# A change to a kernel

A Trainium2 kernel in raw Bass. Each change is traced through the code before it is run; then its result is given, and at the end why.

## The inputs

From the reference program:

~~~python
D_MODEL = 1024
BATCH = 1
SEQ = 512
DEPTH = 2
N_A = DEPTH // 2
N_B = DEPTH - N_A
N_META = 16
POOL_WINDOWS = (2, 4, 8, 16)
N_POOL_GROUPS = len(POOL_WINDOWS)
POOL_GROUP_DIM = D_MODEL // N_POOL_GROUPS
MAX_WINDOW = max(POOL_WINDOWS)
N_HEADS = 8
QK_NOPE_DIM = 128
QK_ROPE_DIM = 64
V_HEAD_DIM = 128
Q_LORA_RANK = 384
KV_LORA_RANK = 256
ROPE_THETA = 10000.0
ATTN_SCALE = (QK_NOPE_DIM + QK_ROPE_DIM) ** -0.5
Q_BLOCK = 128
N_EXPERT_GROUPS = 4
EXPERTS_PER_GROUP = 8
N_EXPERTS = N_EXPERT_GROUPS * EXPERTS_PER_GROUP
TOP_K_IN_GROUP = 2
D_EXPERT = 256
MOE_GROUP_ROWS = 256
RMS_EPS = 1e-6
NEG_INF = -1e30
RG_WIDTH = D_MODEL // 2
RG_BLOCKS = 8
RG_BLOCK = RG_WIDTH // RG_BLOCKS
CONV_WIDTH = 4
RG_C = 8.0
GLA_HEADS = 4
GLA_VDIM = D_MODEL // 2
GLA_KDIM = GLA_VDIM // 2
GLA_HK = GLA_KDIM // GLA_HEADS
GLA_HV = GLA_VDIM // GLA_HEADS
GLA_LOWRANK = 16
GLA_GATE_TAU = 16.0
GLA_CHUNK = 64
EVEN_IN = 2 * RG_WIDTH + 2 * GLA_KDIM + 2 * GLA_VDIM + GLA_LOWRANK
def setup_inputs(seed=0):
    out = dict(first_inputs(seed))
    for name, value in second_inputs(seed + 1).items():
        if name != "x":
            out[name + "_2"] = value
    return out
def setup_inputs(seed=0):
    import zlib
    import numpy as np
    out = dict(_drawn_inputs(seed))
    spreads = {}
    factors = {'b_norm': 5.401,
     'b_q_norm': 5.091,
     'kv_norm': 3.217,
     'kv_lat_norm': 3.559,
     'router_g_bias': 4.789,
     'ev_conv_b_2': 3.733,
     'ev_rg_ba_2': 64.0,
     'ev_rg_bx_2': 35.915,
     'ev_gla_w_up_2': 3.919,
     'ev_gla_b_up_2': 8.0,
     'ev_gla_norm_g_2': 6.846,
     'od_b_f_2': 38.208,
     'od_q_norm_g_2': 8.0,
     'od_k_norm_g_2': 8.0,
     'mlp_b1_2': 4.284,
     'mlp_b2_2': 2.949}
    for name, (base, spread) in spreads.items():
        noise = np.random.default_rng([zlib.crc32(name.encode()), seed]).standard_normal(out[name].shape)
        drawn = base * np.exp(spread * noise) if base else spread * noise
        out[name] = __import__('jax').numpy.asarray(drawn.astype(out[name].dtype))
    for name, factor in factors.items():
        out[name] = (out[name] * factor).astype(out[name].dtype)
    return out
~~~

## The kernel

This version passes the check below. Parts that the changes do not touch are left out, as marked.

~~~python
import concourse.bass as bass
from concourse import mybir
from contextlib import ExitStack
F32 = mybir.dt.float32
F32R = mybir.dt.float32r
I32 = mybir.dt.int32
ALU = mybir.AluOpType
ACT = mybir.ActivationFunctionType
AX = mybir.AxisListType
P = 128
D = 1024
DK = D // P
SEQ, META = 512, 16
XT = SEQ // P
KEYS = SEQ + META
# ... lines 16 to 18 left out
HALF = 512
# ... lines 20 to 26 left out
HEADS, NOPE, ROPE, VD = 8, 128, 64, 128
QR, KVR = 384, 256
MLA_SCALE = (NOPE + ROPE) ** -0.5
# ... lines 30 to 35 left out
    def step(self, *label, by=1):
        self.n += by
        if label:
            self.mark(*label)
        return self.sem, by
# ... lines 41 to 56 left out
        self.A, self.V, self.T, self.G, self.S = (
            self.counter(n) for n in ("scalar_done", "vector_done", "tensor_done", "gpsimd_done", "sync_done"))
# ... lines 59 to 62 left out
    def after(self, *label, i=None, lag=0):
        if label not in self.marks:
            assert not self.marks.get("complete"), label
            return self.A.sem, 1
        key, n, loop = self.marks[label]
        p = self.counter(key)
        if i is None:
            return p.sem, n
        k = self.marks.get(loop, 0)
        return p.sem, n - lag * k + i * k
    def at(self, name, shape, offset, dtype=F32):
        size = 4
        for s in shape[1:]:
            size *= s
        assert offset % 32 == 0 and offset + size <= self.nc.sbuf_usable_end, (name, offset, size)
        self.end = offset + (size + 31) // 32 * 32
        return self.nc.alloc_sbuf_tensor_at(name, shape, dtype, offset=offset)
# ... lines 80 to 103 left out
def const(k, name, rows=P):
    at, w = _C[name]
    return k.CONST[0:rows, at:at + w]
def param(k, name, i=0, n=None, rows=P):
    at, w = _R[name]
# ... lines 109 to 111 left out
def flat(k, a, b, rows=P):
    return k.PS[0:rows, :, :].rearrange("p a b -> p (a b)")[:, a:b]
# ... lines 114 to 158 left out
def norm_scalar(k, act, name, tiles, mode):
# ... lines 160 to 166 left out
    for t in tiles if mode else []:
        c0, w = tile_col(t)
        for half in range(2):
# ... lines 170 to 173 left out
            if mode == "pair":
                act.activation(k.XH[:, rows, c0:c0 + w], src[:, :, 0:w], ACT.Copy).then_inc(
                    *k.A.step(name, "hi", t, half))
            elif mode == "pool":
                c0, w = (2 * META + t * P, P) if t < XT else (META, META)
                act.activation(k.XP[:, rows, c0:c0 + w], src[:, :, 0:w], ACT.Copy).then_inc(
                    *k.A.step(name, "out", t, half))
            else:
                if t >= 2:
                    act.wait_ge(*k.after(name, "logits", t - 2))
                act.activation(k.XF[:, t % 2, rows, :], src, ACT.Copy).then_inc(*k.A.step(name, "out", t, half))
def norm_vector(k, dve, name, tiles, mode, gain):
# ... lines 186 to 190 left out
    def lows(t):
        c0, w = tile_col(t)
        for half in range(2):
# ... lines 194 to 196 left out
            dve.wait_ge(*k.after(name, "hi", t, half))
            dve.tensor_tensor(k.XL[:, rows, c0:c0 + w], src[:, :, 0:w], k.XH[:, rows, c0:c0 + w].bitcast(F32),
                              ALU.subtract).then_inc(*k.V.step(name, "out", t, half))
    for t in tiles:
        if t >= 2:
            dve.wait_ge(*k.after(name, "turned", t - 2, 1))
# ... lines 203 to 211 left out
def norm_tensor(k, pe, name, tiles):
    for t in tiles:
        pe.wait_ge(*k.after(name, "xn", t))
        for half in range(2):
# ... lines 216 to 221 left out
            mm.then_inc(*k.T.step(name, "turned", t, half))
# ... lines 223 to 227 left out
def pool_gpsimd(k, pool):
    load_counts(k, pool)
    pool.memset(k.XP[:, :, 0:META], 0.0).then_inc(*k.G.step())
    pool.memset(k.PA[:, :, :], 0.0).then_inc(*k.G.step())
    pool.memset(k.PB[:, :, :], 0.0).then_inc(*k.G.step("pads"))
def pool_scalar(k, act):
    norm_scalar(k, act, "pool", range(XT + 1), "pool")
    split_high(k, act, LOOK)
    for g in range(4):
        act.wait_ge(*k.after("pooled", g))
        act.activation(k.XH[:, 2 * g:2 * g + 2, 0:SEQ], k.PL[:, :, META:KEYS], ACT.Copy).then_inc(*k.A.step())
        act.activation(k.XH[:, 2 * g:2 * g + 2, SEQ:KEYS], k.PL[:, :, 0:META], ACT.Copy).then_inc(
            *k.A.step("pool hi", g))
def pool_vector(k, dve):
# ... lines 242 to 246 left out
    for g in range(4):
# ... lines 248 to 250 left out
        for level in range(g + 1):
# ... lines 252 to 254 left out
            dve.tensor_tensor(nxt[:, :, META:META + KEYS], cur[:, :, META:META + KEYS],
                              cur[:, :, META - d:META - d + KEYS], ALU.add).then_inc(*k.V.step())
# ... lines 257 to 259 left out
        dve.tensor_tensor(out[:, :, META:META + KEYS], cur[:, :, META:META + KEYS],
                          k.RC[:, g:g + 1, :].to_broadcast([P, 2, KEYS]), ALU.mult).then_inc(*k.V.step())
        dve.wait_ge(*k.V.now())
        if g:
            dve.wait_ge(*k.after("pool hi", g - 1))
# ... lines 265 to 267 left out
        dve.wait_ge(*k.after("pool hi", g))
# ... lines 269 to 273 left out
    for t in range(XT + 1):
        n = tile_col(t)[1]
        for half in range(2):
# ... lines 277 to 283 left out
            dve.tensor_tensor(k.H[0:n, t, cols], k.H[0:n, t, cols], k.TMP[0:n, 0, :], ALU.add).then_inc(*k.V.step())
# ... lines 285 to 309 left out
        mm = pe.matmul(k.PS[:, 4, t * w:(t + 1) * w], k.XF[:, t % 2, j, :], k.WR[:, j, :], start=(j == 0), stop=(j == DK - 1))
# ... lines 311 to 318 left out
        mm = pe.matmul(out, const(k, "upper"), k.PICK[:, t, :], start=(t == 0), stop=True)
    for t in range(T):
        mm = pe.matmul(k.PS[:, 6, 0:NE], const(k, "ones"), k.PICK[:, t, :], start=(t == 0), stop=(t == T - 1))
    mm.then_inc(*k.T.step("ranked", L))
def route_scalar(k, act, L, T):
    norm_scalar(k, act, f"route{L}", range(T), "router")
    act.wait_ge(*k.after("group logits", L))
    act.activation(k.EG[:, 0:T, :], k.DG[:, 0:T, :], ACT.Exp).then_inc(*k.A.step("group exp", L))
    act.wait_ge(*k.after("gap", L))
    act.activation(k.E2[:, 0:T], k.GAP[:, 0:T], ACT.Exp).then_inc(*k.A.step("gap exp", L))
# ... lines 329 to 336 left out
def route_vector(k, dve, L, T):
# ... lines 338 to 340 left out
    V = k.V
# ... lines 342 to 345 left out
    at, _ = _R["rbias"]
    bias = k.PARAM[:, at + L * w:at + (L + 1) * w].unsqueeze(1).to_broadcast([P, T, w])
    dve.tensor_tensor(lg, k.PS[:, 4, 0:T * w].rearrange("p (t w) -> p t w", t=T), bias, ALU.add).then_inc(*V.step())
# ... lines 349 to 357 left out
    at, _ = _C["rev"]
# ... lines 359 to 366 left out
    for n, hit in enumerate((k.HIT1[:, 0:T, :], k.HIT2[:, 0:T, :])):
        top = k.RM[:, 2 + n, 0:T]
        dve.wait_ge(*V.now())
        dve.tensor_reduce(top, le, AX.X, ALU.max).then_inc(*V.step())
        dve.wait_ge(*V.now())
        dve.tensor_tensor(hit, le, bc(top, NE), ALU.is_equal).then_inc(*V.step())
# ... lines 373 to 378 left out
    at, _ = _C["valid"]
# ... lines 380 to 392 left out
    cnt, nb, end = k.CNT[:, 0, :], k.CNT[:, 1, :], k.CNT[:, 2, :]
# ... lines 394 to 400 left out
    dve.tensor_tensor_scan(end, const(k, "ones")[:, 0:NE], nb, 0.0, ALU.mult, ALU.add).then_inc(*V.step())
# ... lines 402 to 417 left out
    at, _ = _C["absent"]
# ... lines 419 to 425 left out
    at, _ = _C["blocks"]
# ... lines 427 to 480 left out
def loop_high(k, act, c0, q, i):
# ... lines 482 to 487 left out
    act.activation(k.WH[s % SPLIT_SLOTS][:, :], k.RAW[(c0 + q) % RAW_SLOTS][:, :], ACT.Copy).then_inc(*k.A.step("high", c0 + q))
def loop_low(k, dve, c0, q, i):
# ... lines 490 to 493 left out
    dve.wait_ge(*k.after("high", c0 + q, i=i, lag=0))
# ... lines 495 to 499 left out
def loop_pair(k, pe, c0, q, i):
    lag = 1 if q < LOOK else 0
    pe.wait_ge(*k.after("high", c0 + q, i=i, lag=lag))
# ... lines 503 to 505 left out
def moe_tensor(k, pe, L, c0):
    s0 = k.SPLIT_NO[c0]
    T = k.T
    pe.wait_ge(*k.after("moe prologue high", L))
    pe.wait_ge(*k.after("moe prologue low", L))
    with pe.Fori(0, NBLK // BODY) as i:
        T.enter(i)
        def turn(j):
            pe.wait_ge(*k.after("gathered", L, j, i=i, lag=0 if j else 1))
            pe.wait_ge(*k.after("moe x lo", L, (j - 1) % BODY, i=i, lag=0 if j else 1))
            for f in range(DK):
                mm = pe.transpose(flat(k, f * P, f * P + P), k.XG[:, j % 2, f * P:(f + 1) * P], const(k, "ident"))
                if f == 3:
                    mm.then_inc(*T.step("moe turned", L, j, 0))
            mm.then_inc(*T.step("moe turned", L, j, 1))
        for j in range(BODY):
# ... lines 522 to 540 left out
            mm.then_inc(*T.step("hidden turned", L, j))
# ... lines 542 to 554 left out
def moe_scalar(k, act, L, c0):
    A = k.A
    split_high(k, act, c0 - 1)
    act.wait_ge(*k.after("used", k.SPLIT_NO[c0] - 1))
    for q in range(LOOK):
        act.wait_ge(*k.after("raw", c0 + q, i=0))
        s = (k.SPLIT_NO[c0] + q) % SPLIT_SLOTS
        act.activation(k.WH[s][:, :], k.RAW[(c0 + q) % RAW_SLOTS][:, :], ACT.Copy).then_inc(*A.step("moe prologue high", L))
    with act.Fori(0, NBLK // BODY) as i:
        A.enter(i)
        def x_high(j):
            for half in range(2):
                act.wait_ge(*k.after("moe turned", L, j, half, i=i))
                act.wait_ge(*k.after("gate up", L, (j - 1) % BODY, i=i, lag=0 if j else 1))
                act.activation(k.XGH[:, 4 * half:4 * half + 4, :].rearrange("p a b -> p (a b)"), k.PS[:, half, :],
                               ACT.Copy).then_inc(*A.step("moe x hi", L, j, half))
        x_high(0)
        for j in range(BODY):
# ... lines 573 to 580 left out
            act.wait_ge(*k.after("hidden turned", L, j, i=i))
            act.wait_ge(*k.after("down", L, (j - 1) % BODY, **prev))
            act.activation(k.HTH[:, :, :].rearrange("p a b -> p (a b)"), k.PS[:, 3, 0:DE], ACT.Copy).then_inc(
# ... lines 584 to 587 left out
            act.activation(k.YB[:, j % 2, 0:HALF], k.PS[:, 4, :], ACT.Copy).then_inc(*A.step("moe y", L, j, 0))
# ... lines 589 to 592 left out
def moe_vector(k, dve, L, c0):
    V = k.V
    split_low(k, dve, c0 - 1)
    dve.wait_ge(*k.after("moe prologue high", L))
# ... lines 597 to 602 left out
    with dve.Fori(0, NBLK // BODY) as i:
        V.enter(i)
        def x_low(j):
            for half in range(2):
                dve.wait_ge(*k.after("moe x hi", L, j, half, i=i))
# ... lines 608 to 611 left out
        for j in range(BODY):
# ... lines 613 to 616 left out
            dve.wait_ge(*k.after("hidden turned", L, (j - 1) % BODY, **prev))
# ... lines 618 to 620 left out
            dve.wait_ge(*k.after("hidden hi", L, j, i=i))
# ... lines 622 to 627 left out
            dve.tensor_copy(k.YB[:, j % 2, HALF:D], k.PS[:, 5, :]).then_inc(*V.step("moe y", L, j, 1))
# ... lines 629 to 636 left out
def moe_gpsimd(k, pool, L, c0):
# ... lines 638 to 653 left out
    if L == 0:
        for n, p in enumerate(xg[1:] + ys):
            pool.dma_start(k.PRIME[:, n, :], k.dram["const"][:, 0:8]).then_inc(*p.step(by=16))
    gather(0, 0)
    with pool.Fori(0, NBLK // BODY) as i:
        for p in xg + ys + [G]:
            p.enter(i)
        for j in range(BODY):
            pool.wait_ge(*k.after("moe turned", L, (j - 1) % BODY, 1, i=i, lag=0 if j else 1))
# ... lines 663 to 691 left out
def high(k, act, dst, src, *label):
    act.activation(dst, src, ACT.Copy).then_inc(*k.A.step(*label))
def low(k, dve, dst, src, hi, *label):
    dve.tensor_tensor(dst, src, hi.bitcast(F32), ALU.subtract).then_inc(*k.V.step(*label))
# ... lines 696 to 713 left out
    at, _ = _C[name]
    h = ROPE // 2
    return k.CONST[:, at + t0 * h:at + (t0 + nt) * h].rearrange("p (t f) -> p t f", t=nt)
def latent_tensor(k, pe, *_):
# ... lines 718 to 734 left out
    pe.wait_ge(*k.after("c normed"))
    pe.wait_ge(*k.after("k turned by position"))
    for t in range(XT + 1):
# ... lines 738 to 744 left out
        pe.transpose(k.PS[:, b, 2 * P:2 * P + n], k.KRD[0:n, t, :], k.CONST[0:n, 0:n]).then_inc(*k.T.step("ck turned", t))
# ... lines 746 to 781 left out
def latent_scalar(k, act, *_):
# ... lines 783 to 786 left out
    for t in range(XT + 1):
        n = tile_col(t)[1]
        act.wait_ge(*k.after("c", t))
        act.activation(k.CB[0:n, t, :], k.PS[0:n, 4 + t % 4, 0:CWID], ACT.Copy).then_inc(*k.A.step("c copied", t))
# ... lines 791 to 794 left out
    act.activation(k.RT[:, 0:XT + 1], k.SS[:, 0:XT + 1], ACT.Sqrt, scale=1.0 / KVR, bias=const(k, "eps")).then_inc(
        *k.A.step("c root"))
    split_high(k, act, c + 3)
    for t in range(XT + 1):
        c0, n = tile_col(t)
        act.wait_ge(*k.after("ck turned", t))
        src = k.PS[:, t % 4, 0:2 * P].rearrange("p (a c) -> p a c", a=2)[:, :, 0:n]
        high(k, act, k.CKH[:, :, c0:c0 + n], src, "ck hi", t)
        act.activation(k.KR[:, c0:c0 + n], k.PS[:, t % 4, 2 * P:2 * P + n], ACT.Copy).then_inc(*k.A.step("kr", t))
    for r in range(2 * HEADS + 2 * (XT + 1)):
        if r == 2 * HEADS:
            split_high(k, act, c + 3 + LOOK)
        if r % 2 == 0:
            dst, src = kv_place(k, r)
            act.wait_ge(*k.after("kv", r))
            act.activation(dst, src, ACT.Copy).then_inc(*k.A.step("kv out", r))
def latent_vector(k, dve, *_):
# ... lines 812 to 814 left out
    for t in range(XT + 1):
        dve.wait_ge(*k.after("latent", "turned", t, 1))
# ... lines 817 to 821 left out
    for t in range(XT + 1):
        dve.scalar_tensor_tensor(out=k.CN[:, t, :], in0=k.CB[:, t, 0:KVR], scalar=k.RS[:, t:t + 1], in1=param(k, "kvrow"),
                                 op0=ALU.mult, op1=ALU.mult).then_inc(*k.V.step("c normed"))
# ... lines 825 to 827 left out
    dve.tensor_copy(k.KRD[:, :, ROPE:P], k.KRD[:, :, 0:ROPE]).then_inc(*k.V.step("k turned by position"))
# ... lines 829 to 841 left out
def query_tensor(k, pe, *_):
# ... lines 843 to 856 left out
    for t in range(XT):
        pe.wait_ge(*k.after("cq normed", t))
        for f in range(3):
            mm = pe.transpose(k.PS[:, t, f * P:(f + 1) * P], k.CQN[:, t, f * P:(f + 1) * P], const(k, "ident"))
        mm.then_inc(*k.T.step("cq turned", t))
    wh, wl = chunk_pair(k, pe, c + 2)
    for t in range(XT):
        pe.wait_ge(*k.after("cq lo", t))
        for f in range(3):
            w = slice(f * HALF, f * HALF + HALF)
# ... lines 867 to 870 left out
    for t in range(XT):
        pe.wait_ge(*k.after("qr rotated", t))
        for f in range(4):
            mm = pe.transpose(k.PS[:, t, f * P:(f + 1) * P], k.QRB[:, t % 2, f * P:(f + 1) * P], const(k, "ident"))
        mm.then_inc(*k.T.step("qr turned", t))
# ... lines 876 to 887 left out
def query_scalar(k, act, *_):
# ... lines 889 to 896 left out
    act.activation(k.RT[:, 0:XT], k.SS[:, 0:XT], ACT.Sqrt, scale=1.0 / QR, bias=const(k, "eps")).then_inc(*k.A.step("cq root"))
    split_high(k, act, c + 3)
    for t in range(XT):
        act.wait_ge(*k.after("cq turned", t))
        high(k, act, k.CQH[:, :, t * P:(t + 1) * P], k.PS[:, t, 0:QR].rearrange("p (a c) -> p a c", a=3), "cq hi", t)
    for t in range(XT):
        act.wait_ge(*k.after("qr turned", t))
        act.activation(k.QRT[:, :, t * P:(t + 1) * P], k.PS[:, t, :].rearrange("p (a c) -> p a c", a=4), ACT.Copy).then_inc(
            *k.A.step("qr out", t))
    split_high(k, act, c + 4)
    for h in range(HEADS):
# ... lines 908 to 910 left out
        act.activation(k.QN[:, h, :], k.PS[:, 4 + h % 4, :], ACT.Copy).then_inc(*k.A.step("qn out", h))
def query_vector(k, dve, *_):
# ... lines 913 to 919 left out
    for t in range(XT):
        dve.scalar_tensor_tensor(out=k.CQN[:, t, :], in0=k.PS[:, 4 + t, 0:QR], scalar=k.RS[:, t:t + 1], in1=param(k, "qrow"),
                                 op0=ALU.mult, op1=ALU.mult).then_inc(*k.V.step("cq normed", t))
    split_low(k, dve, c + 3)
    for t in range(XT):
        dve.wait_ge(*k.after("cq hi", t))
        cols = slice(t * P, (t + 1) * P)
        low(k, dve, k.CQL[:, :, cols], k.PS[:, t, 0:QR].rearrange("p (a c) -> p a c", a=3), k.CQH[:, :, cols], "cq lo", t)
    for t in range(XT):
        dve.wait_ge(*k.after("qr", t))
        if t >= 2:
            dve.wait_ge(*k.after("qr turned", t - 2))
# ... lines 932 to 939 left out
def mla_span(u):
    h, i = divmod(u, XT)
    a = (2 * (u % 2)) * HALF + HALF - P * (i + 1)
    return h, i, a, P * (i + 1) + META
UNITS = HEADS * XT
def attend_tensor(k, pe, *_):
    def scores(u):
        h, i, a, n = mla_span(u)
        if u >= 2:
            pe.wait_ge(*k.after("prob", u - 2))
        q, keys = slice(i * P, (i + 1) * P), slice(0, (i + 1) * P)
        r = slice(64 * (h % 2), 64 * (h % 2) + 64)
        out = flat(k, a, a + n - META)
        pe.matmul(out, k.QN[:, h, q], k.KT[:, h, keys], start=True, stop=False)
        pe.matmul(out, k.QRT[r, h // 2, q], k.KR[r, keys], start=False, stop=False)
        pe.matmul(flat(k, a + n - META - P, a + n - META), const(k, "ident"), const(k, "future"), start=False, stop=True)
# ... lines 956 to 970 stand in the diff
            pe.wait_ge(*k.after("o lo", u - 2))
# ... lines 972 to 1004 stand in the diff
        h, i, a, n = mla_span(u)
        dve.wait_ge(*k.after("scores", u))
        if u >= 2:
            dve.wait_ge(*k.after("prob", u - 2))
        dve.wait_ge(*V.now())
        dve.tensor_reduce(k.TOP[:, u % 2:u % 2 + 1], flat(k, a, a + n), AX.X, ALU.max).then_inc(*V.step())
# ... lines 1011 to 1033 stand in the diff
            wh, wl = chunk_pair(k, pe, c + 2 * half + q)
            for t in range(XT):
                for f in range(4):
                    w = slice(f * HALF, f * HALF + HALF)
                    mm = products(pe, k.PS[:, 4 * half + t, :], ah[:, 4 * q + f, t * P:(t + 1) * P],
                                  al[:, 4 * q + f, t * P:(t + 1) * P], wh[:, w], wl[:, w],
# ... lines 1040 to 1045 left out
def attout_tensor(k, pe):
    rows_tensor(k, pe, "att rows", k.FIRST[("attout",)], k.OTH, k.OTL)
def attout_scalar(k, act):
    split_high(k, act, k.FIRST[("attout",)] + 3)
def attout_vector(k, dve):
    split_low(k, dve, k.FIRST[("attout",)] + 3)
    for half in range(2):
        for t in range(XT):
            dve.wait_ge(*k.after("att rows", half, t))
            cols = slice(half * HALF, half * HALF + HALF)
            dve.tensor_tensor(k.H[:, t, cols], k.H[:, t, cols], k.PS[:, 4 * half + t, :], ALU.add).then_inc(*k.V.step())
def last_scalar(k, act):
    norm_scalar(k, act, "last", range(XT), None)
def last_vector(k, dve):
# ... lines 1060 to 1063 left out
    for t in range(XT):
        dve.scalar_tensor_tensor(out=k.H[:, t, :], in0=k.H[:, t, :], scalar=k.RS[:, t:t + 1], in1=row(k, "final"),
# ... lines 1066 to 1068 left out
def ada_scalar(k, act, s):
# ... lines 1070 to 1072 left out
    for f in range(DK):
# ... lines 1074 to 1076 left out
        high(k, act, k.XH[:, f, 0:SEQ], k.UT[:, f % 2, :], "u hi", s, f)
def ada_vector(k, dve, s):
# ... lines 1079 to 1082 left out
    for q in range(2 * DK):
        f, half = divmod(q, 2)
# ... lines 1085 to 1097 left out
    at, _ = _R["adab"]
# ... lines 1099 to 1104 left out
    dve.scalar_tensor_tensor(out=g, in0=flat(k, 2 * HALF, 4 * HALF), scalar=1.0, in1=g, op0=ALU.add, op1=ALU.add).then_inc(
        *k.V.step())
    dve.wait_ge(*k.V.now())
    for f in range(DK):
        def u(f):
            dve.wait_ge(*k.after("x turned", s, f))
# ... lines 1111 to 1116 left out
        if f + 1 < DK:
            if f >= 1:
                dve.wait_ge(*k.after("u hi", s, f - 1))
            u(f + 1)
        dve.wait_ge(*k.after("u hi", s, f))
        low(k, dve, k.XL[:, f, 0:SEQ], k.UT[:, f % 2, :], k.XH[:, f, 0:SEQ], "u lo", s, f)
def ada_tensor(k, pe, s):
# ... lines 1124 to 1126 left out
    for m in range(2 * DK):
        pe.matmul(k.PS[:, 0, m:m + 1], k.ACC[:, m * P:(m + 1) * P], const(k, "ones")[:, 0:1], start=True, stop=True)
    for half in range(2):
        mm = pe.matmul(k.PS[:, 2 + half, :], const(k, "ones"), k.ACC[:, 2 * D + half * HALF:2 * D + (half + 1) * HALF],
# ... lines 1131 to 1134 left out
def turn_x(k, pe, s, f):
    if f >= 4:
        pe.wait_ge(*k.after("u", s, f - 4))
    for t in range(XT):
        mm = pe.transpose(k.PS[:, 4 + f % 4, t * P:(t + 1) * P], k.H[:, t, f * P:(f + 1) * P], const(k, "ident"))
    mm.then_inc(*k.T.step("x turned", s, f))
def residual(k, dve, half, t, y, s, n):
    cols = slice(half * HALF, half * HALF + HALF)
# ... lines 1143 to 1146 left out
    dve.scalar_tensor_tensor(out=k.H[:, t, cols], in0=k.H[:, t, cols], scalar=ALPHA, in1=tmp,
                             op0=ALU.mult, op1=ALU.add).then_inc(*k.V.step())
def layernorm_vector(k, dve, s):
    V = k.V
    k.V.mark("row done", f"gate{s}")
    for t in range(XT):
        for half in range(2):
            dve.bn_stats(k.BN[:, t, 6 * half:6 * half + 6], k.H[:, t, half * HALF:(half + 1) * HALF]).then_inc(*V.step())
# ... lines 1155 to 1163 left out
    for t in range(XT):
        dve.tensor_scalar(k.H[:, t, :], k.H[:, t, :], k.MV[:, t, 0:1], k.RS[:, t:t + 1], ALU.subtract, ALU.mult).then_inc(*V.step())
        dve.wait_ge(*V.now())
        dve.tensor_tensor(k.H[:, t, :], k.H[:, t, :], row(k, f"lng{s}"), ALU.mult).then_inc(*V.step())
        dve.wait_ge(*V.now())
        dve.tensor_tensor(k.H[:, t, :], k.H[:, t, :], row(k, f"lnb{s}"), ALU.add).then_inc(*V.step())
    V.mark("row done", f"lng{s}")
    V.mark("row done", f"lnb{s}")
def layernorm_scalar(k, act, s):
    act.wait_ge(*k.after("moments", s))
    act.activation(k.RT[:, 0:XT], k.MV[:, :, 1:2].rearrange("p t o -> p (t o)"), ACT.Sqrt, bias=const(k, "lneps")).then_inc(
# ... lines 1175 to 1202 left out
        mm = products(pe, k.PS[0:16, 0, :], wh[:, w], wl[:, w], k.XH[:, f, 0:SEQ], k.XL[:, f, 0:SEQ], f == 0, f == DK - 1)
    mm.then_inc(*k.T.step("used", k.SPLIT_NO[c + 10]))
    k.T.mark("ev z")
def even_in_scalar(k, act):
    c = k.FIRST[("even_in",)]
    split_high(k, act, c + LOOK)
    for m in range(EVT):
# ... lines 1210 to 1213 left out
        if m < 4:
            dst, f, scale = k.XR[:, m, 3:3 + SEQ], ACT.Copy, 1.0
        elif m < 8:
            dst, f, scale = k.YR[:, m - 4, :], ACT.Gelu_apprx_tanh, 1.0
        elif m < 10:
            dst, f, scale = k.GQ[:, m - 8, :], ACT.Copy, 0.125
        elif m < 12:
            dst, f, scale = k.GK[:, m - 10, :], ACT.Copy, 1.0
        else:
            dst, f, scale = k.GS[:, m - 12, :], ACT.Silu, 1.0
        act.activation(dst, src, f, scale=scale).then_inc(*k.A.step("ev out", m))
    split_high(k, act, c + 10)
    act.wait_ge(*k.after("ev v"))
    for t in range(XT):
        act.activation(k.GV[:, t, :], k.PS[:, 4 + t, :], ACT.Copy).then_inc(*k.A.step())
    act.wait_ge(*k.after("ev z"))
    act.activation(k.ZL[:, :], k.PS[0:16, 0, :], ACT.Copy).then_inc(*k.A.step())
# ... lines 1231 to 1237 left out
    V = k.V
# ... lines 1239 to 1254 left out
def log_sigmoid_scalar(k, act, e, *label):
    act.wait_ge(*k.after(*label, "abs"))
    act.activation(e, e, ACT.Exp, scale=-1.0).then_inc(*k.A.step(*label, "exp"))
def lru_gpsimd(k, pool):
    pool.dma_start(k.H[:, XT, :], k.dram["rg"]).then_inc(*k.counter("rg_loaded").step("rg", by=16))
# ... lines 1260 to 1270 left out
def lru_scalar(k, act):
    A = k.A
    log_sigmoid_scalar(k, act, k.LM[:, 1, :], "lam")
    for m in range(RGT):
# ... lines 1275 to 1279 left out
        act.activation(k.LT[:, 1, :], k.PS[:, 2 * (m % 2), :], ACT.Sigmoid, bias=param(k, "ba", m, 1)).then_inc(*A.step())
        act.activation(k.LT[:, 2, :], k.PS[:, 2 * (m % 2) + 1, :], ACT.Sigmoid, bias=param(k, "bx", m, 1)).then_inc(*A.step("gates out", m))
        act.wait_ge(*A.now())
        act.activation(k.LT[:, 3, :], k.LT[:, 1, :], ACT.Exp, scale=k.LM[:, 0, m:m + 1]).then_inc(*A.step())
        act.activation(k.LT[:, 4, :], k.LT[:, 1, :], ACT.Tanh, scale=k.LM[:, 4, m:m + 1]).then_inc(*A.step("decays", m))
# ... lines 1285 to 1288 left out
def lru_vector(k, dve):
    V = k.V
# ... lines 1291 to 1299 left out
    for m in range(RGT):
        if m:
            dve.wait_ge(*k.after("mix hi", m - 1))
# ... lines 1303 to 1318 left out
        dve.wait_ge(*k.after("mix hi", m))
# ... lines 1320 to 1324 left out
def gla_tensor(k, pe):
    T = k.T
    pe.wait_ge(*k.after("wup"))
    for j in range(2):
        mm = pe.matmul(k.PS[:, j, :], k.WUP[:, j * P:(j + 1) * P], k.ZL[:, :], start=True, stop=True)
        mm.then_inc(*T.step("gate logits", j))
    for j in range(2):
# ... lines 1332 to 1334 left out
        mm.then_inc(*T.step("k end turned", j))
# ... lines 1336 to 1346 left out
    for h in range(GH):
# ... lines 1348 to 1355 left out
        mm.then_inc(*T.step("gla scores", h))
# ... lines 1357 to 1371 left out
        pe.matmul(k.PS[:, 4 + h % 2, :], const(k, "ones"), k.GT[:, h % 2, :], start=True, stop=True).then_inc(
            *T.step("gla sums", h))
def gla_scalar(k, act):
    A = k.A
    x, e, z, q = (k.LT[:, n, :] for n in range(4))
    for j in range(2):
        log_sigmoid_scalar(k, act, e, "gla", j)
        act.wait_ge(*k.after("bcum", j))
        act.activation(q, z, ACT.Exp).then_inc(*A.step("exp b", j))
        act.activation(e, z, ACT.Exp, scale=-1.0).then_inc(*A.step("exp -b", j))
        act.activation(k.DCY[:, j, :], z[:, GCH - 1:SEQ:GCH], ACT.Exp).then_inc(*A.step())
        act.wait_ge(*k.after("b end", j))
        act.activation(x, x, ACT.Exp).then_inc(*A.step("exp end", j))
    for j in range(2):
        act.wait_ge(*k.after("k end turned", j))
        act.activation(k.KET[:, j, :, :].rearrange("p a b -> p (a b)"), k.PS[:, 2 + j, :], ACT.Copy).then_inc(
            *A.step("k end out", j))
    for h in range(GH):
# ... lines 1390 to 1394 left out
        act.activation(k.GT[:, h % 2, :], k.PS[:, 4 + h % 2, :], ACT.Sqrt, scale=1.0 / P, bias=const(k, "eps")).then_inc(
# ... lines 1396 to 1398 left out
def gla_vector(k, dve):
    V = k.V
# ... lines 1401 to 1437 left out
    for h in range(GH):
        dve.wait_ge(*k.after("gla scores", h))
# ... lines 1440 to 1451 left out
        dve.wait_ge(*k.after("mix hi", 4 + h))
# ... lines 1453 to 1497 left out
def mlp_scalar(k, act, s):
    c = k.FIRST[("mlp", s)]
    split_high(k, act, c + LOOK)
    for f4 in range(QT):
        for m in range(QM):
# ... lines 1503 to 1508 left out
            act.activation(k.MT[:, r % 2, :], k.PS[:, r % 4, :], ACT.Relu,
                           bias=param(k, "b1", 32 * (s // 2) + r, 1)).then_inc(*k.A.step("relu", s, r))
# ... lines 1511 to 1517 left out
def mlp_vector(k, dve, s):
# ... lines 1519 to 1521 left out
    for f4 in range(QT):
        for m in range(QM):
# ... lines 1524 to 1529 left out
            dve.wait_ge(*k.after("mlp hi", s, r))
            low(k, dve, k.HL[:, m, :], k.MS[:, r % 2, :], k.HH[:, m, :], "mlp lo", s, r)
        for half in range(2):
            cols = slice(half * HALF, half * HALF + HALF)
# ... lines 1534 to 1549 left out
FH = 16
def fox_in_tensor(k, pe):
    c = k.FIRST[("fox_in",)]
    def sums(m):
# ... lines 1554 to 1556 left out
        pe.matmul(k.PS[:, 4 + m % 2, :], const(k, "pairs"), k.FX[:, m % 2, :], start=True, stop=True).then_inc(
# ... lines 1558 to 1574 left out
        mm = products(pe, k.PS[0:16, 6, :], wh[:, w], wl[:, w], k.XH[:, f, 0:SEQ], k.XL[:, f, 0:SEQ], f == 0, f == DK - 1)
    mm.then_inc(*k.T.step("used", k.SPLIT_NO[c + 8]))
    k.T.mark("fox f")
    for half in range(2):
        for q in range(2):
            wh, wl = chunk_pair(k, pe, c + 9 + 2 * half + q)
            for t in range(XT):
                if q == 0:
                    pe.wait_ge(*(k.after("fox v", 0, t) if half else k.after("fox qk", FT - 4 + t)))
                for f in range(4):
                    w = slice(f * HALF, f * HALF + HALF)
# ... lines 1586 to 1589 left out
def fox_in_scalar(k, act):
    c = k.FIRST[("fox_in",)]
    split_high(k, act, c + LOOK)
    for m in range(FT):
# ... lines 1594 to 1600 left out
        act.activation(k.FX[:, m % 2, :], k.PS[:, 4 + m % 2, :], ACT.Sqrt, scale=1.0 / FOX_HD, bias=const(k, "eps")).then_inc(
# ... lines 1602 to 1605 left out
    for half in range(2):
# ... lines 1607 to 1609 left out
        for t in range(XT):
            act.activation(k.FV[:, t, half * HALF:(half + 1) * HALF], k.PS[:, t, :], ACT.Copy).then_inc(*k.A.step("fox v", half, t))
def fox_in_vector(k, dve):
    V = k.V
# ... lines 1614 to 1639 left out
FUNITS = FH * XT
def fox_tensor(k, pe):
    def scores(u):
        h, i = divmod(u, XT)
        m, r = h // 2, slice(64 * (h % 2), 64 * (h % 2) + 64)
        n = (i + 1) * P
        if u >= 2:
            pe.wait_ge(*k.after("fprob", u - 2))
        out = k.PS[:, u % 2, 0:n]
        pe.matmul(out, k.FQ[r, m, i * P:(i + 1) * P], k.FK[r, m, 0:n], start=True, stop=False)
# ... lines 1650 to 1656 stand in the diff
            pe.wait_ge(*k.after("fpt", u - 2))
# ... lines 1658 to 1675 stand in the diff
        act.wait_ge(*k.after("ftop", u))
        if u >= 2:
            act.wait_ge(*k.after("fprob turned", u - 2))
        act.activation(k.FP[:, u % 2, 0:n], k.PS[:, u % 2, 0:n], ACT.Exp, bias=k.TOP[:, 2 + u % 2:3 + u % 2],
                       accum_out=k.SUM[:, u % 2:u % 2 + 1]).then_inc(*k.A.step("fprob", u))
    prob(0)
    for u in range(FUNITS):
        n = (u % XT + 1) * P
# ... lines 1684 to 1692 stand in the diff
        n = (u % XT + 1) * P
        dve.wait_ge(*k.after("fscores", u))
        if u >= 2:
            dve.wait_ge(*k.after("fprob", u - 2))
        dve.wait_ge(*V.now())
        dve.tensor_reduce(k.TOP[:, u % 2:u % 2 + 1], k.PS[:, u % 2, 0:n], AX.X, ALU.max).then_inc(*V.step())
# ... lines 1699 to 1719 stand in the diff
        wh, wl = chunk_pair(k, pe, c + m // 2)
        if m >= 4:
            pe.wait_ge(*k.after("gate sigmoid", m - 4))
        for f in range(DK):
            w = slice(((m % 2) * DK + f) * P, ((m % 2) * DK + f + 1) * P)
            mm = products(pe, k.PS[:, m % 4, :], wh[:, w], wl[:, w], k.XH[:, f, 0:SEQ], k.XL[:, f, 0:SEQ], f == 0, f == DK - 1)
# ... lines 1726 to 1730 left out
def fox_out_scalar(k, act):
    c = k.FIRST[("fox_out",)]
    split_high(k, act, c + LOOK)
    for m in range(DK):
# ... lines 1735 to 1741 left out
        high(k, act, k.OH[:, m, :], k.FX[:, m % 2, :], "gated hi", m)
    split_high(k, act, c + 7)
def fox_out_vector(k, dve):
    c = k.FIRST[("fox_out",)]
    split_low(k, dve, c + LOOK)
    for m in range(DK):
# ... lines 1748 to 1751 left out
        dve.wait_ge(*k.after("gated hi", m))
# ... lines 1753 to 1758 left out
def place_rest(k, nc, top):
    k.QN = k.at("q_nope", [P, HEADS, SEQ], k.SCR)
    k.KT = k.at("k_nope", [P, HEADS, KEYS], k.end)
    k.VAL = k.at("values", [P, XT, D], k.end)
    k.KR = k.at("k_rope", [P, KEYS], k.end)
# ... lines 1764 to 1767 left out
    k.TRB = k.at("rotate_b", [P, XT + 1, ROPE // 2], k.end)
    k.CKH = k.at("ck_high", [P, 2, KEYS], k.XHAT, F32R)
    k.CKL = k.at("ck_low", [P, 2, KEYS], k.end, F32R)
    k.CQN = k.at("cq_norm", [P, XT, QR], k.SCR)
    k.QRT = k.at("q_rope", [P, HEADS // 2, SEQ], k.XHAT)
    a = k.end
# ... lines 1774 to 1781 stand in the diff
    k.OTL = k.at("o_low", [P, HEADS, SEQ], k.XLAT, F32R)
    k.ACC = k.at("ada_sums", [P, 3 * D], k.SCR)
    k.UT = k.at("u_tile", [P, 2, SEQ], k.end)
    k.XR = k.at("rg_in", [P, RGT, SEQ + 3], k.SCR)
    k.YR = k.at("rg_gate", [P, RGT, SEQ], k.end)
    yr = k.end - RGT * SEQ * 4
# ... lines 1788 to 1801 left out
    k.RESID = k.at("residual_tmp", [P, 2, HALF], k.SCR)
    k.FL = k.at("fox_forget", [16, 2, SEQ], k.SPARE)
    k.HH = k.at("mlp_high", [P, QM, SEQ], k.SCR + 2 * HALF * 4, F32R)
    k.HL = k.at("mlp_low", [P, QM, SEQ], k.end, F32R)
    k.YA = k.at("mlp_y", [P, XT, D], k.end)
    k.MT = k.at("mlp_relu", [P, 2, SEQ], k.SPARE)
    k.MS = k.at("mlp_square", [P, 2, SEQ], k.SCR)
    k.FQ = k.at("fox_q", [P, DK, SEQ], k.SCR)
    fk = k.end
    k.FK = k.at("fox_k", [P, DK, SEQ], fk)
    fv = k.end
    k.FV = k.at("fox_v", [P, XT, D], fv)
# ... lines 1814 to 1820 stand in the diff
          query_scalar, "attend": attend_scalar, "attout": attout_scalar, "last": last_scalar, "ada": ada_scalar,
          "layernorm": layernorm_scalar, "even_in": even_in_scalar, "lru": lru_scalar, "gla": gla_scalar,
          "even_out": even_out_scalar, "mlp": mlp_scalar, "fox_in": fox_in_scalar, "fox": fox_scalar, "fox_out":
          fox_out_scalar}
VECTOR = {"pool": pool_vector, "route": route_vector, "moe": moe_vector, "combine": combine_vector, "latent":
# ... lines 1826 to 1863 left out
def program(nc, ctx, marks, dram, out, stop=None):
# ... lines 1865 to 1881 left out
    k.end = 16512
# ... lines 1883 to 1885 left out
    k.H = k.at("h", [P, XT + 1, D], k.end)
    k.SPARE = k.end - D * 4
    k.CONST = k.at("const", [P, CONSTW], k.end)
# ... lines 1889 to 1893 left out
    k.TOP = k.at("tops", [P, 8], k.end)
# ... lines 1895 to 1897 left out
    k.SCC = k.at("scale", [P, DK], k.end)
# ... lines 1899 to 1905 left out
    k.XH = k.at("x_high", [P, DK, KEYS], k.end, F32R)
    k.XLAT = k.end
    k.XL = k.at("x_low", [P, DK, KEYS], k.end, F32R)
    k.SCR = k.end
    k.PS = ctx.enter_context(nc.psum_tensor("psum", [P, 8, HALF], F32))
    top = nc.sbuf_usable_end // 32 * 32
# ... lines 1912 to 1914 left out
    k.XP = k.at("xp", [P, DK, META + KEYS], a)
    k.PA = k.at("window_a", [P, 2, META + KEYS], k.end)
    k.PB = k.at("window_b", [P, 2, META + KEYS], k.end)
    k.PL = k.at("pooled", [P, 2, KEYS], k.end)
    k.TMPAT = k.end
    k.TMP = k.at("mix_tmp", [P, 1, HALF], k.SCR)
    k.RC = k.at("rcnt", [P, 4, KEYS], k.TMPAT)
# ... lines 1922 to 1972 left out
    def _(sync):
        sync.dma_start(k.CONST[:, :], dram["const"]).then_inc(*k.counter("const_loaded").step("const", by=16))
        sync.dma_start(k.H[:, 0:XT, :], dram["x"].rearrange("(t p) d -> p t d", p=P)).then_inc(
            *k.counter("x_loaded").step("x", by=16))
        sync.wait_ge(*k.after("meta zero"))
        sync.dma_start(k.H[0:META, XT, :], dram["meta"]).then_inc(*k.counter("meta_loaded").step("meta", by=16))
# ... lines 1979 to 1991 left out
        sync.dma_start(out.rearrange("(t p) d -> p t d", p=P), k.H[:, 0:XT, :]).then_inc(
# ... lines 1993 to 1995 left out
    def _(pool):
        pool.memset(k.H[:, XT, :], 0.0).then_inc(*k.G.step("meta zero"))
# ... lines 1998 to 2028 left out
    def _(act):
        act.wait_ge(*k.after("const"))
        act.wait_ge(*k.after("param"))
        act.wait_ge(*k.after("x"))
        act.wait_ge(*k.after("meta"))
        run("scalar", SCALAR, act, k.A)
    @block.vector
    def _(dve):
        dve.wait_ge(*k.after("const"))
        dve.wait_ge(*k.after("param"))
        dve.wait_ge(*k.after("x"))
        dve.wait_ge(*k.after("meta"))
        run("vector", VECTOR, dve, k.V)
    @block.tensor
    def _(pe):
        pe.wait_ge(*k.after("const"))
# ... lines 2045 to 2049 left out
        at, w = _C[name]
# ... lines 2051 to 2079 left out
        at, w = _R[name]
# ... lines 2081 to 2191 left out
~~~

## The check

Each version is built for the chip and then run in the instruction-level simulator with its race detector on. The run must end, and the outputs must be finite and agree with the reference within bounds. A version can fail by a data race, a semaphore race, a deadlock, NaN or inf, wrong values, a read of memory that it has not written, or a refusal by the build. The simulator fills memory that was never written with NaN and refuses most reads of bytes that still belong to an earlier tile.

## Change 1, to the kernel above

~~~diff
--- before.py
+++ after.py
@@ -956,15 +956,17 @@
         out = flat(k, a + n - META, a + n)
         pe.matmul(out, k.QN[:, h, q], k.KT[:, h, SEQ:KEYS], start=True, stop=False)
         pe.matmul(out, k.QRT[r, h // 2, q], k.KR[r, SEQ:KEYS], start=False, stop=True).then_inc(*k.T.step("scores", u))
-    def rest(u):
+    def turn(u):
         h, i, a, n = mla_span(u)
         pe.wait_ge(*k.after("prob normed", u))
         if u >= 1:
             pe.wait_ge(*k.after("pt", u - 1))
             pe.wait_ge(*k.after("pt meta", u - 1))
         for j in range(i + 1):
-            pe.transpose(flat(k, (4 + 0) * HALF + j * P, 4 * HALF + (j + 1) * P), k.PR[:, u % 2, j * P:(j + 1) * P], const(k, "ident"))
-        pe.transpose(k.PS[0:META, 5, 0:P], k.PR[:, u % 2, n - META:n], const(k, "ident")).then_inc(*k.T.step("prob turned", u))
+            pe.transpose(flat(k, (4 + 0) * HALF + j * P, 4 * HALF + (j + 1) * P), k.PR[u % 2][:, j * P:(j + 1) * P], const(k, "ident"))
+        pe.transpose(k.PS[0:META, 5, 0:P], k.PR[u % 2][:, n - META:n], const(k, "ident")).then_inc(*k.T.step("prob turned", u))
+    def values(u):
+        h, i, a, n = mla_span(u)
         pe.wait_ge(*k.after("pt", u))
         pe.wait_ge(*k.after("pt meta", u))
         if u >= 2:
@@ -972,33 +974,42 @@
         v = slice(h * VD, (h + 1) * VD)
         out = k.PS[:, 6 + u % 2, 0:P]
         for j in range(i + 1):
-            pe.matmul(out, k.VAL[:, j, v], k.PT[:, j, :], start=(j == 0), stop=False)
-        pe.matmul(out, k.H[0:META, XT, v], k.PT[0:META, 4, :], start=False, stop=True).then_inc(*k.T.step("o", u))
+            pe.matmul(out, k.VAL[:, j, v], k.PT[u % 2][:, j, :], start=(j == 0), stop=False)
+        pe.matmul(out, k.H[0:META, XT, v], k.PT[u % 2][0:META, XT - 1 + u % 2, :], start=False, stop=True).then_inc(*k.T.step("o", u))
     scores(0)
+    scores(1)
     for u in range(UNITS):
-        if u + 1 < UNITS:
-            scores(u + 1)
-        rest(u)
+        turn(u)
+        if u + 2 < UNITS:
+            scores(u + 2)
+        if u >= 1:
+            values(u - 1)
+    values(UNITS - 1)
 def attend_scalar(k, act, *_):
     def prob(u):
         h, i, a, n = mla_span(u)
         act.wait_ge(*k.after("top", u))
         if u >= 2:
             act.wait_ge(*k.after("prob turned", u - 2))
-        act.activation(k.PR[:, u % 2, 0:n], flat(k, a, a + n), ACT.Exp, scale=MLA_SCALE, bias=k.TOP[:, 2 + u % 2:3 + u % 2],
+        act.activation(k.PR[u % 2][:, 0:n], flat(k, a, a + n), ACT.Exp, scale=MLA_SCALE, bias=k.TOP[:, 2 + u % 2:3 + u % 2],
                        accum_out=k.SUM[:, u % 2:u % 2 + 1]).then_inc(*k.A.step("prob", u))
+    def o_high(u):
+        h, i, a, n = mla_span(u)
+        act.wait_ge(*k.after("o", u))
+        high(k, act, k.OTH[:, h, i * P:(i + 1) * P], k.PS[:, 6 + u % 2, 0:P], "o hi", u)
     prob(0)
     for u in range(UNITS):
         h, i, a, n = mla_span(u)
         if u + 1 < UNITS:
             prob(u + 1)
         act.wait_ge(*k.after("prob turned", u))
+        if u >= 2:
+            act.wait_ge(*k.after("o", u - 2))
+        act.activation(k.PT[u % 2][:, 0:i + 1, :].rearrange("p a b -> p (a b)"), flat(k, 4 * HALF, 4 * HALF + (i + 1) * P),
+                       ACT.Copy).then_inc(*k.A.step("pt", u))
         if u >= 1:
-            act.wait_ge(*k.after("o", u - 1))
-        act.activation(k.PT[:, 0:i + 1, :].rearrange("p a b -> p (a b)"), flat(k, 4 * HALF, 4 * HALF + (i + 1) * P),
-                       ACT.Copy).then_inc(*k.A.step("pt", u))
-        act.wait_ge(*k.after("o", u))
-        high(k, act, k.OTH[:, h, i * P:(i + 1) * P], k.PS[:, 6 + u % 2, 0:P], "o hi", u)
+            o_high(u - 1)
+    o_high(UNITS - 1)
 def attend_vector(k, dve, *_):
     V = k.V
     def top(u):
@@ -1011,23 +1022,33 @@
         dve.wait_ge(*V.now())
         dve.tensor_scalar(k.TOP[:, 2 + u % 2:3 + u % 2], k.TOP[:, u % 2:u % 2 + 1], -MLA_SCALE, None, ALU.mult).then_inc(
             *V.step("top", u))
-    top(0)
-    for u in range(UNITS):
+    def normed(u):
         h, i, a, n = mla_span(u)
-        if u + 1 < UNITS:
-            top(u + 1)
         dve.wait_ge(*k.after("prob", u))
         dve.wait_ge(*V.now())
         dve.reciprocal(k.TOP[:, 4 + u % 2:5 + u % 2], k.SUM[:, u % 2:u % 2 + 1]).then_inc(*V.step())
         dve.wait_ge(*V.now())
-        dve.tensor_scalar(k.PR[:, u % 2, 0:n], k.PR[:, u % 2, 0:n], k.TOP[:, 4 + u % 2:5 + u % 2], None, ALU.mult).then_inc(
+        dve.tensor_scalar(k.PR[u % 2][:, 0:n], k.PR[u % 2][:, 0:n], k.TOP[:, 4 + u % 2:5 + u % 2], None, ALU.mult).then_inc(
             *V.step("prob normed", u))
-        dve.wait_ge(*k.after("prob turned", u))
-        if u >= 1:
-            dve.wait_ge(*k.after("o", u - 1))
-        dve.tensor_copy(k.PT[0:META, 4, :], k.PS[0:META, 5, 0:P]).then_inc(*V.step("pt meta", u))
+    def o_low(u):
+        h, i, a, n = mla_span(u)
         dve.wait_ge(*k.after("o hi", u))
         low(k, dve, k.OTL[:, h, i * P:(i + 1) * P], k.PS[:, 6 + u % 2, 0:P], k.OTH[:, h, i * P:(i + 1) * P], "o lo", u)
+    top(0)
+    normed(0)
+    top(1)
+    for u in range(UNITS):
+        if u + 1 < UNITS:
+            normed(u + 1)
+        dve.wait_ge(*k.after("prob turned", u))
+        if u >= 2:
+            dve.wait_ge(*k.after("o", u - 2))
+        dve.tensor_copy(k.PT[u % 2][0:META, XT - 1 + u % 2, :], k.PS[0:META, 5, 0:P]).then_inc(*V.step("pt meta", u))
+        if u + 2 < UNITS:
+            top(u + 2)
+        if u >= 1:
+            o_low(u - 1)
+    o_low(UNITS - 1)
 def rows_tensor(k, pe, name, c, ah, al):
     for half in range(2):
         for q in range(2):
@@ -1650,7 +1671,7 @@
         pe.matmul(out, const(k, "ident")[0:16, h:h + 1].to_broadcast([16, P]), k.FL[:, 0, 0:n], start=False, stop=False)
         pe.matmul(k.PS[:, u % 2, n - P:n], const(k, "ident"), const(k, "future"), start=False, stop=True).then_inc(
             *k.T.step("fscores", u))
-    def rest(u):
+    def turn(u):
         h, i = divmod(u, XT)
         pe.wait_ge(*k.after("fprob normed", u))
         if u >= 2:
@@ -1658,18 +1679,24 @@
         for j in range(i + 1):
             mm = pe.transpose(k.PS[:, 2 + u % 2, j * P:(j + 1) * P], k.FP[:, u % 2, j * P:(j + 1) * P], const(k, "ident"))
         mm.then_inc(*k.T.step("fprob turned", u))
+    def values(u):
+        h, i = divmod(u, XT)
         pe.wait_ge(*k.after("fpt", u))
         if u >= 2:
             pe.wait_ge(*k.after("fo out", u - 2))
         out = k.PS[64 * (h % 2):64 * (h % 2) + 64, 4 + u % 2, 0:P]
         for j in range(i + 1):
-            mm = pe.matmul(out, k.FV[:, j, h * 64:(h + 1) * 64], k.FPT[:, j * P:(j + 1) * P], start=(j == 0), stop=(j == i))
+            mm = pe.matmul(out, k.FV[:, j, h * 64:(h + 1) * 64], k.FPT[u % 2][:, j * P:(j + 1) * P], start=(j == 0), stop=(j == i))
         mm.then_inc(*k.T.step("fo", u))
     scores(0)
+    scores(1)
     for u in range(FUNITS):
-        if u + 1 < FUNITS:
-            scores(u + 1)
-        rest(u)
+        turn(u)
+        if u + 2 < FUNITS:
+            scores(u + 2)
+        if u >= 1:
+            values(u - 1)
+    values(FUNITS - 1)
 def fox_scalar(k, act):
     def prob(u):
         n = (u % XT + 1) * P
@@ -1684,9 +1711,9 @@
         if u + 1 < FUNITS:
             prob(u + 1)
         act.wait_ge(*k.after("fprob turned", u))
-        if u >= 1:
-            act.wait_ge(*k.after("fo", u - 1))
-        act.activation(k.FPT[:, 0:n], k.PS[:, 2 + u % 2, 0:n], ACT.Copy).then_inc(*k.A.step("fpt", u))
+        if u >= 2:
+            act.wait_ge(*k.after("fo", u - 2))
+        act.activation(k.FPT[u % 2][:, 0:n], k.PS[:, 2 + u % 2, 0:n], ACT.Copy).then_inc(*k.A.step("fpt", u))
 def fox_vector(k, dve):
     V = k.V
     def top(u):
@@ -1699,21 +1726,30 @@
         dve.wait_ge(*V.now())
         dve.tensor_scalar(k.TOP[:, 2 + u % 2:3 + u % 2], k.TOP[:, u % 2:u % 2 + 1], -1.0, None, ALU.mult).then_inc(
             *V.step("ftop", u))
-    top(0)
-    for u in range(FUNITS):
-        h, i = divmod(u, XT)
-        n = (i + 1) * P
-        if u + 1 < FUNITS:
-            top(u + 1)
+    def normed(u):
+        n = (u % XT + 1) * P
         dve.wait_ge(*k.after("fprob", u))
         dve.wait_ge(*V.now())
         dve.reciprocal(k.TOP[:, 4 + u % 2:5 + u % 2], k.SUM[:, u % 2:u % 2 + 1]).then_inc(*V.step())
         dve.wait_ge(*V.now())
         dve.tensor_scalar(k.FP[:, u % 2, 0:n], k.FP[:, u % 2, 0:n], k.TOP[:, 4 + u % 2:5 + u % 2], None, ALU.mult).then_inc(
             *V.step("fprob normed", u))
+    def out(u):
+        h, i = divmod(u, XT)
         r = slice(64 * (h % 2), 64 * (h % 2) + 64)
         dve.wait_ge(*k.after("fo", u))
         dve.tensor_copy(k.FQ[r, h // 2, i * P:(i + 1) * P], k.PS[r, 4 + u % 2, 0:P]).then_inc(*V.step("fo out", u))
+    top(0)
+    normed(0)
+    top(1)
+    for u in range(FUNITS):
+        if u + 1 < FUNITS:
+            normed(u + 1)
+        if u + 2 < FUNITS:
+            top(u + 2)
+        if u >= 1:
+            out(u - 1)
+    out(FUNITS - 1)
 def fox_out_tensor(k, pe):
     c = k.FIRST[("fox_out",)]
     for m in range(DK):
@@ -1774,8 +1810,8 @@
     k.QRB = k.at("q_rope_rows", [P, 2, SEQ], a)
     k.TQA = k.at("rotate_c", [P, HEADS, ROPE // 2], k.end)
     k.TQB = k.at("rotate_d", [P, HEADS, ROPE // 2], k.end)
-    k.PR = k.at("prob", [P, 2, KEYS], a)
-    k.PT = k.at("prob_turned", [P, XT + 1, P], k.end)
+    k.PR = [k.at("prob_even", [P, KEYS - P], a), k.at("prob_odd", [P, KEYS], k.end)]
+    k.PT = [k.at("prob_turned_even", [P, XT, P], k.end), k.at("prob_turned_odd", [P, XT + 1, P], k.end)]
     k.CQH = k.at("cq_high", [P, 3, SEQ], k.XLAT, F32R)
     k.CQL = k.at("cq_low", [P, 3, SEQ], k.end, F32R)
     k.OTH = k.at("o_high", [P, HEADS, SEQ], k.SCR, F32R)
@@ -1814,7 +1850,7 @@
     fx = k.end
     k.FX = k.at("fox_tmp", [P, 2, SEQ], fx)
     k.FP = k.at("fox_prob", [P, 2, SEQ], fx)
-    k.FPT = k.at("fox_prob_turned", [P, SEQ], k.SPARE + SEQ * 4)
+    k.FPT = [k.at("fox_prob_turned_even", [P, SEQ - P], k.end), k.at("fox_prob_turned_odd", [P, SEQ], k.SPARE + SEQ * 4)]
     k.OH = k.at("fox_high", [P, DK, SEQ], fk, F32R)
     k.OL = k.at("fox_low", [P, DK, SEQ], fv, F32R)
 SCALAR = {"pool": pool_scalar, "route": route_scalar, "moe": moe_scalar, "latent": latent_scalar, "query":
~~~

### Trace

1. The hunks, in order.
- attend_tensor: `rest` becomes `turn` and `values`. `k.PR` and `k.PT` become lists indexed by u % 2. The meta rows move to index `XT - 1 + u % 2`. The loop is now turn(u), scores(u+2), values(u-1). PSUM banks 0-7 are involved.
- attend_scalar: the `pt` write waits for "o" u-2 instead of u-1, and `o_high` trails by one unit.
- attend_vector: `normed` and `o_low` are split out. The order is normed(u+1), pt meta u, top(u+2), o_low(u-1).
- fox_tensor, fox_scalar and fox_vector: the same shift, with `k.FPT` as a list and banks 0-5.
- place_rest: new PR, PT and FPT tensors.

2. Do the shapes fit the parity? XT is 4, so even u has i in {0, 2} and odd u has i in {1, 3}. Even n is at most 3·128+16 = 400, and `[P, KEYS - P]` is 400 columns. Odd n is at most 528 = KEYS. For PT, even units fill j = 0..2 and use index 3 for meta, with shape XT = 4. Odd units fill j = 0..3 and use index 4, with shape 5. FPT even needs 384 = SEQ-P and odd needs 512. Every index is in bounds.

3. Where do PR and PT land? QRT starts at XHAT and takes 4·512·4 = 8192 bytes, so a = XHAT+8192. PR even is 1600 bytes, PR odd 2112, PT even 4·128·4 = 2048, and PT odd 2560. They sum to 8320, giving an end of XHAT+16512. XL begins at XHAT + 8·528·4 = XHAT+16896. So OTL at XLAT is not touched, with 384 bytes spare.

4. Are the bytes under the new PR/PT free? They hold QRB, TQA, TQB, the tail of CKL and old XH columns. The first write, prob(0), waits for "top" 0, a vector count that stands behind all vector work of the query stage. Also, scalar has already waited for "qr turned" in `query_scalar`, so the transposes that read QRB are complete. PE reads of XH and CKL precede those transposes, and the Trainium skill states that matmuls start and complete in program order. The PT writes come later still, after "prob turned". No reader of old contents remains.

5. Does the MLA pipeline stall? PE issues S0, S1, T0, S2, T1, S3, V0, T2, S4, V1.
- Trip 0: T0 needs normed 0, which needs prob 0 and top 0. Vector emits top 0, normed 0, top 1, so this resolves. Scalar runs prob 1 (top 1, from S1), then pt 0 after T0. Vector runs normed 1, pt meta 0, then top 2, which needs S2. S2 needs only prob 0.
- Trip 1: prob 2 needs top 2 and turned 0, both available. T1 needs normed 1, pt 0 and pt meta 0. S3 needs prob 1, and V0 needs pt 0. Scalar's o_high(0) waits for V0, which needs nothing later from scalar. Vector's normed 2 needs prob 2, top 3 needs S3, and o_low(0) needs o hi 0.
- Middle, u = 30: T30 needs normed 30 (vector trip 29) and pt 29. S32 needs prob 30. V29 needs pt 29 and o lo 27, emitted in vector trip 28. Scalar's pt 30 needs o 28, from PE trip 29.
- End: trip 63 does T63 and V62, then V63 needs pt 63 and o lo 61 (vector trip 62). Scalar's o_high(62) and o_high(63) follow pt 63, and the two o_low calls follow those. No cycle appears.

6. Is any MLA PSUM bank shared without order? Banks 0-1 serve even u and 2-3 odd u. S(u+2) waits for prob u, and prob u waits for top u, so both readers are past. Bank 4 is rewritten by T(u) after pt u-1, and bank 5 after pt meta u-1. Bank 6+u%2 is rewritten by V(u) after "o lo" u-2, and o_low follows "o hi", so the two readers of the bank never overlap. Each accumulation group is issued without another group entering its bank.

7. Buffer reuse in MLA. PT slot: scalar and vector both wait for "o" u-2, the last read of that slot, where the removed wait covered the single buffer. PR slot: `prob` waits for "prob turned" u-2. The SUM column is overwritten by prob(u+2) after turned u, which follows normed u and so its reciprocal. TOP columns 2+u%2: top waits for "prob" u-2. TOP columns 4+u%2 are separated by `dve.wait_ge(*V.now())` before each reciprocal. `normed` keeps both V.now waits, the second for its same-engine read-after-write.

8. OTH lies on QN at SCR: could o_high clobber a later query? `k.OTH[:, h, i * P:(i + 1) * P]` covers exactly the QN columns that scores(u) reads, and no other unit reads them. Running scores further ahead only moves reads earlier. At the stage end, o hi 63 and o lo 63 are still the last scalar and vector steps, as before, so the order seen by `rows_tensor` is unaltered. The inside of `chunk_pair` is left out.

9. Fox order. PE: S0, S1, T0, S2, T1, S3, V0. Vector: ftop 0, normed 0, ftop 1, then normed(u+1), top(u+2), out(u-1). At trip u, fprob u+1 needs ftop u+1 from trip u-1 and turned u-1. S(u+2) follows T(u) and needs fprob u. V(u-1) needs fpt u-1 and "fo out" u-3, from trip u-2. At the end, V63 needs fo out 61, emitted in vector trip 62, and out(63) follows V63. It resolves.

10. Fox banks and buffers. Bank 2+u%2: T(u) keeps its wait on "fpt" u-2. Bank 4+u%2: V(u) waits "fo out" u-2. Banks 0/1 wait for fprob u-2. The FPT slot is rewritten after "fo" u-2. `out` writes FQ columns that only scores(u) read, long complete. FP slot: fprob waits for turned u-2.

11. FPT even placement: FQ, FK and FV take 16384 bytes each from SCR, FP ends at SCR+53248, and the new tensor ends at SCR+54784. The odd one keeps SPARE+2048. The total against `sbuf_usable_end`, and whatever stands near `top`, depend on left-out lines, so no sum can be formed. Growth is 1536 bytes. The printed QN, KT, VAL and KR already reach SCR+51776.

12. The riskiest new access is PT's reuse with two units in flight. `act.wait_ge(*k.after("o", u - 2))` and its vector twin close it, and step 5 finds no cycle. The one open point is the left-out layout beyond SCR+53248. The forecast is a pass.

Verdict before the run: it passes the check (chance of passing: 85 in 100).

### Result

The version passed the check.

## Why change 1 passed

A near version failed with a data race:

~~~text
RaceCondition: Single-core race (core 0)
WRITE(o_low_144) without proper synchronization with prior op READ(prob_turned_odd_140) which is PE instruction #2733, but this WRITE is only synchronized with PE instructions through #2722.
Prior Instruction I-10104 :  PE Matmult out=[dt.float32@psum_set+3584:[[4096, 128], [1, 128]]] in=[dt.float32@prob_turned_odd_140_set+128:[[640, 128], [1, 128]], dt.float32@values_123_set+1024:[[4096, 128], [1, 128]]] start_tensor_calc=False stop_tensor_calc=False tile_size=(128, 128) tile_position=(0, 0) 
[cut]
~~~

From that version to this one:

~~~diff
--- before.py
+++ after.py
@@ -1811,6 +1811,6 @@
     k.TQA = k.at("rotate_c", [P, HEADS, ROPE // 2], k.end)
     k.TQB = k.at("rotate_d", [P, HEADS, ROPE // 2], k.end)
-    k.PR = [k.at("prob_even", [P, KEYS - P], a), k.at("prob_odd", [P, KEYS], a + (KEYS - P) * 4)]
-    k.PT = [k.at("prob_turned_even", [P, XT, P], k.end), k.at("prob_turned_odd", [P, XT + 1, P], k.end + XT * P * 4)]
+    k.PR = [k.at("prob_even", [P, KEYS - P], a), k.at("prob_odd", [P, KEYS], k.end)]
+    k.PT = [k.at("prob_turned_even", [P, XT, P], k.end), k.at("prob_turned_odd", [P, XT + 1, P], k.end)]
     k.CQH = k.at("cq_high", [P, 3, SEQ], k.XLAT, F32R)
     k.CQL = k.at("cq_low", [P, 3, SEQ], k.end, F32R)
~~~

The easiest break is the room between `k.PT` and `k.OTL`. `at` advances `self.end`, so in the passing line each `k.end` already stands past the tensor before it. From `a` (taken as XHAT+8192; XHAT's own line is left out), 1600 + 2112 + 2048 + 2560 bytes end at XHAT+16512, 384 below XLAT at XHAT+16896.

The near version writes `k.end + XT * P * 4` after the even tensor has already moved `k.end`, so it adds 2048 twice. `prob_turned_odd` then spans XHAT+16000 to 18560, 1664 bytes into `o_low`. PR odd is at the same address in both.

The message's matmul reads `prob_turned_odd` from element 128, with head 0 of `values` and bank 7: the j=1 term of an odd unit. Elements 224 to 255 share bytes with `o_low` columns 0 to 31, which only `o_low(0)` writes. The pair is therefore likely `o_low(0)` against `values(1)`: `o_low(0)` waits for "o hi" 0, hence "o" 0, and nothing makes it wait for "o" 1. `values(3)` waits for "o lo" 1, so it is ordered. The deciding rule, that a write races with another engine's access to shared bytes when the two are unordered, comes from the check and the message.

On a chip. No chip run of this version is shown, and a pass in the simulator leaves that open.

The trace in hindsight. The forecast was right. Step 3 decided it: its 8320-byte sum and 384 spare bytes are exactly what the near version loses.

Step 5 is false at its "middle" and end: "S32 needs prob 30" and "trip 63 does T63 and V62, then V63 needs pt 63 and o lo 61". UNITS is 8·4 = 32, so u = 30 issues no S32; the last trip is 31 with T31 and V30, then V31 needs "o lo" 29, from vector trip 30. Step 8 is false in "o hi 63 and o lo 63": they are 31. Still no cycle.

Steps 8 and 11 rested on left-out lines, and step 3 on XHAT's unseen one; step 12's open layout beyond SCR+53248 is settled for the simulator by the pass.

To carry over. When one buffer is split into several placed in a row by a running end pointer, add up where the last one ends with the pointer's value at each evaluation. Compare that with the next live tensor, here the `o_low` that trails a unit behind.
